# A change to a kernel

A Trainium2 kernel in Tile. Each change is traced through the code before it is run; then its result is given, and at the end why.

## The inputs

From the reference program:

~~~python
D_MODEL = 2048
BATCH = 1
SEQ = 128
DEPTH = 1
DEC_BATCH = 1
DEC_SEQ = 512
PAST_LEN = 128
GRID_W = 64
D_MIX = D_MODEL
D_A = D_MIX // 2
HEAD_A = 64
N_HEADS_A = D_A // HEAD_A
D_B = D_MIX - D_A
N_GROUPS_B = 8
HEAD_B = D_B // N_GROUPS_B
CHUNK = 128
DECAY_LORA = 64
A_LORA = 64
GATE_LORA = 160
C_SHIFT = 3 * D_A + DECAY_LORA + A_LORA + GATE_LORA
P_IN = C_SHIFT + 2 * D_B
D_FF = -(-8 * D_MODEL // (3 * 256)) * 256
RMS_EPS = 1e-6
GN_EPS = HEAD_A * 1e-5
LN_EPS = 1e-5
F32 = jnp.float32
kernel_name = 'hymba_rwkv7_gmlp_flow_step'
_drawn_inputs = setup_inputs
def setup_inputs(seed: int = 0) -> dict:
    key = jax.random.key(seed)
    ks = jax.random.split(key, 32)
    nrm = lambda k, shape, s: jax.random.normal(k, shape, F32) * s
    L = DEPTH
    return {
        'x_prompt': nrm(ks[0], (BATCH, SEQ, D_MODEL), 1.0),
        'x_sample': nrm(ks[1], (DEC_BATCH, DEC_SEQ, D_MODEL), 1.0),
        'state_rwkv': nrm(ks[2], (DEC_BATCH, DEPTH, 2, N_HEADS_A, HEAD_A, HEAD_A), 1.0),
        'c': nrm(ks[3], (DEC_BATCH, D_MODEL), 1.0),
        'c_ctx': nrm(ks[4], (D_MODEL,), 1.0),
        'w_mod': nrm(ks[5], (L, D_MODEL, 6 * D_MODEL), 0.5 * D_MODEL ** -0.5),
        'b_mod': nrm(ks[6], (L, 6 * D_MODEL), 0.02),
        'norm1_g': 1.0 + nrm(ks[7], (L, D_MODEL), 0.05),
        'w_in': nrm(ks[8], (L, D_MODEL, P_IN), D_MODEL ** -0.5),
        'mu_shift': jax.random.uniform(ks[9], (L, 4, C_SHIFT), F32, 0.0, 0.5),
        'w0': jax.random.uniform(ks[10], (L, 2, D_A), F32, -4.0, 1.0),
        'w2': nrm(ks[11], (L, 2, DECAY_LORA, D_A), 0.5 * DECAY_LORA ** -0.5),
        'a0': nrm(ks[12], (L, 2, D_A), 0.5),
        'a2': nrm(ks[13], (L, 2, A_LORA, D_A), 0.5 * A_LORA ** -0.5),
        'g2': nrm(ks[14], (L, GATE_LORA, D_A), GATE_LORA ** -0.5),
        'k_k': 0.85 + nrm(ks[15], (L, D_A), 0.05),
        'k_a': 1.0 + nrm(ks[16], (L, D_A), 0.05),
        'r_k': nrm(ks[17], (L, N_HEADS_A, HEAD_A), 0.1),
        'gn_w': 1.0 + nrm(ks[18], (L, N_HEADS_A, HEAD_A), 0.05),
        'gn_b': nrm(ks[19], (L, N_HEADS_A, HEAD_A), 0.02),
        'gmlp_ln_g': 1.0 + nrm(ks[20], (L, N_GROUPS_B, HEAD_B), 0.05),
        'gmlp_ln_b': nrm(ks[21], (L, N_GROUPS_B, HEAD_B), 0.02),
        'w_spatial': nrm(ks[22], (L, N_GROUPS_B, CHUNK, CHUNK), CHUNK ** -0.5),
        'b_spatial': 1.0 + nrm(ks[23], (L, N_GROUPS_B, CHUNK), 0.05),
        'w_out': nrm(ks[24], (L, D_MIX, D_MODEL), D_MIX ** -0.5),
        'norm2_g': 1.0 + nrm(ks[25], (L, D_MODEL), 0.05),
        'w_ffn_gate': nrm(ks[26], (L, D_MODEL, D_FF), D_MODEL ** -0.5),
        'w_ffn_up': nrm(ks[27], (L, D_MODEL, D_FF), D_MODEL ** -0.5),
        'w_ffn_down': nrm(ks[28], (L, D_FF, D_MODEL), D_FF ** -0.5),
        'final_norm_g': 1.0 + nrm(ks[29], (D_MODEL,), 0.05),
    }
def setup_inputs(seed=0):
    import zlib
    import numpy as np
    out = dict(_drawn_inputs(seed))
    spreads = {}
    factors = {'gn_w': 7.082,
     'gn_b': 21.765,
     'gmlp_ln_g': 7.976,
     'gmlp_ln_b': 31.368,
     'b_spatial': 7.773,
     'norm2_g': 4.023}
    for name, (base, spread) in spreads.items():
        noise = np.random.default_rng([zlib.crc32(name.encode()), seed]).standard_normal(out[name].shape)
        drawn = base * np.exp(spread * noise) if base else spread * noise
        out[name] = __import__('jax').numpy.asarray(drawn.astype(out[name].dtype))
    for name, factor in factors.items():
        out[name] = (out[name] * factor).astype(out[name].dtype)
    return out
~~~

## The kernel

This version passes the check below. Parts that the changes do not touch are left out, as marked.

~~~python
import itertools
import math
from contextlib import ExitStack
import concourse.bass as bass
import concourse.tile as tile
from concourse import mybir
from concourse.masks import make_identity
from concourse._compat import with_exitstack
F32 = mybir.dt.float32
F32R = mybir.dt.float32r
BF16 = mybir.dt.bfloat16
AF = mybir.ActivationFunctionType
ALU = mybir.AluOpType
AX = mybir.AxisListType
PSUM = bass.MemoryType.PSUM
DRAM = bass.MemoryType.DRAM
P = 128
D = 2048
KB = D // P
T = 640
NT = T // P
HALF = T // 2
CH = 64
NCH = T // CH
LAT = 512
SEG = ((0, LAT, 0), (LAT, T, 1))
LATC = [0, 1, 2, 3, 4, 5, 6, 7]
CTXC = [8, 9]
DA = 1024
NPAIR = DA // P
CSH = 3360
DFF = 5632
NFF = DFF // P
RMS_EPS = 1e-6
GN_EPS = 64 * 1e-5
LN_EPS = 1e-5
LEAD = 2
AMIN = 1.5
ADIV = 12.0
RAW = 4
SMIN = 3.0
GRAN = (1, 3)
SDIV = 9.0
HOLD = 68
WAIT = 20
SUBST = 4.6
MODR = 15.5
TOGETHER = 2
PATIENCE = 2.0
SLACK = 1.0
NREC = 8
CHK = (3, 3, 4, 4, 4, 4)
POOLK = (3,)
LAG = 4
LAST_LAG = 3
ROWO = 4
RAWB = 13
# ... lines 58 to 63 stand in the diff
GC0 = math.sqrt(2.0 / math.pi)
GC1 = 0.044715
C_MU = 0
C_MU2 = 96
C_MU3 = 104
C_W0 = 108
C_A0 = 124
C_KK = 140
C_KA = 148
C_RK = 156
C_GW = 164
C_GB = 172
C_N1 = 180
C_N2 = 196
NPRM = 212
F_R, F_G, F_X, F_Z, F_T, REC = 0, 128, 256, 384, 512, 576
class Op:
    RATE = {"tensor_tensor_scan": 2.1, "memset": 0.85, "tensor_scalar": 0.52, "tensor_scalar_mul": 0.52,
            "tensor_scalar_max": 1.0, "tensor_copy": 0.52}
    @staticmethod
    def run_of(x):
        n = 1
        for step, count in reversed(list(x.ap)[1 if x.space != DRAM else 0:]):
            if step != n:
                break
            n *= count
        return n
    def __init__(self, eng, name, fn, args, kw):
        ap = lambda x: hasattr(x, "tensor")
        self.eng, self.run = eng, lambda: fn(*args, **kw)
        outs = [x for x in (kw.get("out", args[0] if args else None), kw.get("accum_out")) if ap(x)]
        rest = [x for k, x in [*enumerate(args), *kw.items()] if ap(x) and not any(x is y for y in outs)]
        self.writes, self.reads = {x.tensor.name for x in outs}, {x.tensor.name for x in rest}
        self.stored = {x.tensor.name for x in outs if x.space == DRAM}
        n = max(math.prod(x.shape[1:]) for x in outs + rest)
        self.bytes, self.tiling = 0, None
        if name == "dma_start":
            run = min(self.run_of(x) for x in (outs[0], args[1]))
            self.bytes = 4 * math.prod(outs[0].shape) * min(4.0, max(1.0, 64 / run))
            self.cost = 0.5 if eng == "SP" else 0.65
        elif eng == "DVE":
            self.cost = 0.16 + 1e-3 * n * self.RATE.get(name, 1.03)
        elif eng == "ACT":
            self.cost = 0.2 + 0.83e-3 * n + 0.09 * any(ap(kw.get(k)) for k in ("scale", "bias"))
        elif eng == "POOL":
            self.cost = 0.05 + 1e-3 * n if name == "memset" else 0.2 + 0.185 * n
        else:
            lhs, rhs = args[1], args[2]
            q = lambda m: 32 if m <= 32 else 64 if m <= 64 else P
            self.tiling = (q(lhs.shape[0]), q(lhs.shape[1])) if name == "matmul" else (P, P)
            n = math.prod(rhs.shape[1:])
            share = P * P // (self.tiling[0] * self.tiling[1])
            least = {1: 0.108, 4: 0.05, 16: 0.016}[share] if self.tiling != (P, 32) else 0.08
            self.cost = max(least, (n / 2400 + 0.0133 if rhs.dtype == F32R else n / 1200) / share)
class Kept:
    def __init__(self, pool, bufs=1):
        self.pool, self.bufs, self.past = pool, bufs, {}
    def tile(self, shape, dtype, name, tag=None, bufs=None):
        kw = dict(tag=tag) if tag else {}
        t = self.pool.tile(shape, dtype, name=name, **kw, **({"bufs": bufs} if bufs else {}))
        old = self.past.setdefault(tag or name, [])
        old.append(t.tensor.name)
        if len(old) > (bufs or self.bufs):
            PRED[t.tensor.name] = old[-1 - (bufs or self.bufs)]
        return t
PRED = {}
class Deferred:
    def __init__(self, eng, engine):
        self.eng, self.engine = eng, engine
    def __getattr__(self, name):
        fn = getattr(self.engine, name)
        return lambda *args, **kw: Op(self.eng, name, fn, args, kw)
class Ring:
    def __init__(self, pool, tag, bufs):
        self.pool, self.tag, self.bufs, self.live = pool, tag, bufs, []
    def free(self):
        while self.live and self.live[0][1]:
            self.live.pop(0)
        return len(self.live) < self.bufs
    def tile(self, shape, dtype, name):
        assert self.free()
        t = self.pool.tile(shape, dtype, tag=self.tag, name=name, bufs=self.bufs)
        self.live.append([t, False])
        return t
# ... lines 148 to 161 left out
    def tile(self, shape, dtype, name):
        tag = self.idle.pop(0)
        t = self.pool.tile(shape, dtype, tag=tag, name=name)
        self.busy[id(t)] = tag, t
        return t
# ... lines 167 to 173 left out
    def tile(self, shape, dtype, name, tag=None, **kw):
        t = dict(tag=tag) if tag else {}
        return self.of.get(tag or name, self.rest).tile(shape, dtype, name=name, **t, **kw)
# ... lines 177 to 270 left out
def flow_step(ctx: ExitStack, tc, x_prompt, x_sample, state_rwkv, c, c_ctx, w_mod, b_mod,
# ... lines 272 to 275 left out
    V, S, G, TE = nc.vector, nc.scalar, nc.gpsimd, nc.tensor
# ... lines 277 to 297 left out
    V.tensor_tensor_scan(out=mask[:, CH:P], data0=ones16, data1=I2, initial=0.0,
                         op0=ALU.mult, op1=ALU.add)
# ... lines 300 to 305 left out
    G.memset(mhalf, -0.5)
# ... lines 307 to 310 left out
    def rsqrt(out, in_):
        return G.tensor_tensor(out=out, in0=in_, in1=bcast(mhalf, in_), op=ALU.pow)
    prm = cp.tile([P, NPRM], F32, name="prm")
    modc = {g: cp.tile([P, KB, 2], F32, name=f"modc{g}") for g in (2, 3, 4, 5)}
    cT = cb.tile([P, 2 * KB + 32], F32, name="cT")
    bcols = cb.tile([P, 4, KB], F32, name="bcols")
    d_o = dp.tile([KB, P, T], F32, name="d_o")
    d_x1 = dp.tile([KB, P, T], F32, name="d_x1")
# ... lines 319 to 335 left out
    def mod_cols(pspool, ms, out, tag="pt"):
        pt = pspool.tile([P, 4, P], F32, tag=tag, name="ptm")
        for cb in range(4):
            TE.transpose(pt[:, cb, :], ms[:, cb * P:(cb + 1) * P], ident)
# ... lines 340 to 344 left out
    def win(ps, kbs, hi, lo, hf, start, stop):
        s = slice(HALF * hf, HALF * hf + HALF)
        for k, kb in enumerate(kbs):
            TE.matmul(ps, hi[:, k, :], h_hi[:, kb, s], start=start and k == 0, stop=False)
            TE.matmul(ps, hi[:, k, :], h_lo[:, kb, s], start=False, stop=False)
            TE.matmul(ps, lo[:, k, :], h_hi[:, kb, s], start=False, stop=stop and kb == kbs[-1])
# ... lines 351 to 367 left out
    with ExitStack() as ph:
        ph.enter_context(tc.manual_schedule(engines={mybir.EngineType.PE, mybir.EngineType.Pool}))
        p0 = ph.enter_context(tc.tile_pool(name="p0", bufs=1))
# ... lines 371 to 387 left out
        V.tensor_scalar(th0, th0, 0.5, 0.5, op0=ALU.mult, op1=ALU.add)
        V.tensor_mul(crow, crow, th0)
        pc = ps0.tile([P, 4, P], F32, tag="pt", name="pc")
        TE.transpose(pc[:, 0, 0:32], crow, ident[0:32, 0:32])
        G.memset(cT, 0.0)
        cT3 = cT[:, 0:2 * KB].rearrange("p (k v) -> p k v", v=2)
# ... lines 394 to 396 left out
        TE.transpose(pp[:, 0, 0:112], rowC, ident[0:112, 0:112])
        bmod = p0.tile([P, 2, KB], F32, name="bmod")
# ... lines 399 to 402 left out
        xnT = p0.tile([P, KB, T], F32, name="xnT")
        ss, rs = (p0.tile([P, NT], F32, name=n) for n in ("ss", "rs"))
        for t in range(NT):
            xt, c1 = xall[:, t, :], slice(t, t + 1)
            S.activation(junk, xt, AF.Square, accum_out=ss[:, c1])
            V.tensor_scalar(ss[:, c1], ss[:, c1], 1.0 / D, RMS_EPS, op0=ALU.mult, op1=ALU.add)
            rsqrt(rs[:, c1], ss[:, c1])
            V.tensor_scalar_mul(xt, xt, rs[:, c1])
        def turn_x(t):
            for q in range(4):
                pt = ps0.tile([P, 4, P], F32, tag="pt", name="ptx")
                for b in range(4):
                    TE.transpose(pt[:, b, :], xall[:, t, (4 * q + b) * P:(4 * q + b + 1) * P], ident)
# ... lines 416 to 418 left out
        G.memset(rowB, 0.0)
        G.memset(rowA, 0.0)
        nA = C_W0
        def rows():
            for m in range(4):
                G.dma_start(rowA[C_MU + 24 * m:C_MU + 24 * m + 24, :],
                                  mu_shift[0, m, 0:3072].rearrange("(r p) -> r p", p=P))
                G.dma_start(rowA[C_MU2 + 2 * m:C_MU2 + 2 * m + 2, :],
                                  mu_shift[0, m, 3072:3328].rearrange("(r p) -> r p", p=P))
                G.dma_start(rowA[C_MU3 + m:C_MU3 + m + 1, 0:32], mu_shift[0, m:m + 1, 3328:3360])
            for off, src in ((C_W0, w0[0].rearrange("d (r p) -> (d r) p", p=P)),
# ... lines 430 to 436 left out
                G.dma_start(rowB[off - nA:off - nA + src.shape[0], :], src)
        def params():
            pp = ptE.tile([P, 4, P], F32, tag="ptE", name="pp")
            TE.transpose(pp[:, 0, :], rowA, ident)
            TE.transpose(pp[:, 1, :], rowB, ident)
# ... lines 442 to 444 left out
        mc = p0.tile([P, 2, KB, 2], F32, name="mc")
        SEGS = (range(0, 2), range(2, 4), range(4, 8), range(8, 12), range(12, 16))
        def modulation(g, kbs):
# ... lines 448 to 451 left out
            for q in range(n):
# ... lines 453 to 455 left out
                for i in range(rows):
                    k = 2 * (rows * q + i)
                    TE.matmul(pm[32 * (i % 4):32 * (i % 4) + 2, 0:n * P], cT[:, k:k + 2], wt[:, i, :],
# ... lines 459 to 464 left out
            for cb in range(n):
                TE.transpose(pt[:, cb, :], ms[:, cb * P:(cb + 1) * P], ident)
# ... lines 467 to 474 left out
        def products(kbs):
            n, first, last = len(kbs), kbs[0] == 0, kbs[-1] == KB - 1
# ... lines 477 to 500 left out
                hf = p0b.tile([P, T], F32, name="hf")
# ... lines 502 to 513 left out
        h_hi = hpool.tile([P, KB, T], F32R, tag="h_hi", name="h_hi")
        h_lo = hpool.tile([P, KB, T], F32R, tag="h_lo", name="h_lo")
# ... lines 516 to 519 left out
        for before, kbs in zip(SEGS, SEGS[1:]):
# ... lines 521 to 607 left out
    oV, oS, oG, oT, oQ = (Deferred(*x) for x in (("DVE", V), ("ACT", S), ("POOL", G), ("PE", TE), ("SP", nc.sync)))
# ... lines 609 to 638 left out
        for hf in range(2):
# ... lines 640 to 670 left out
    def take_k(pr, p, read):
# ... lines 672 to 678 left out
        sq = bk.tile([P, T], F32, tag="t1", name="sqk", bufs=2)
        yield oS.activation(sq, nkk, AF.Square)
        yield slots.free
        pn = slots.tile([P, NT, 2], F32, "pN")
        yield [oT.matmul(pn[:, t, :], sq[:, t * P:(t + 1) * P], bones[:, 0:P:CH], start=True, stop=True) for t in range(NT)]
# ... lines 684 to 687 left out
        rb = bp.tile([P, NT, 2, CH], F32, tag="t2", name="rb", bufs=1)
# ... lines 689 to 698 left out
        for d in range(2):
# ... lines 700 to 715 left out
            L = bp.tile([P, T], F32, tag="t2", name="L", bufs=1)
# ... lines 717 to 831 left out
    def gelu2(xx, g):
        ring = g >= 7
        if ring:
            yield prw.free
            sq = prw.tile([P, T], F32, "praw")
        else:
            sq = bp.tile([P, T], F32, tag="u2", name="gq", bufs=1)
        yield oS.activation(sq, xx, AF.Square)
        yield oV.tensor_scalar(sq, sq, GC1, 1.0, op0=ALU.mult, op1=ALU.add)
        yield oV.tensor_mul(sq, sq, xx)
        yield oS.activation(sq, sq, AF.Tanh, scale=GC0)
        yield oV.scalar_tensor_tensor(out=xx, in0=sq, scalar=1.0, in1=xx, op0=ALU.add, op1=ALU.mult)
        if ring:
            prw.done(sq)
    vts = [None] * 8
    def take_gv(vv, g, read):
# ... lines 848 to 865 left out
        sq = bp.tile([P, NT, P], F32, tag="u2", name="gsq", bufs=1)
        yield oS.activation(sq, vt, AF.Square)
        va = gs.tile([P, NT], F32, name="gva")
        yield oV.tensor_reduce(out=va, in_=sq, axis=AX.X, op=ALU.add)
# ... lines 870 to 898 left out
    G.memset(A1_, 0.0)
    G.memset(TB, 0.0)
# ... lines 901 to 988 left out
    def mod_all():
        n = 0
        for g in (2, 4, 3, 5):
            for kb in range(KB):
# ... lines 993 to 996 left out
                yield [oT.matmul(pmod[32 * j:32 * j + 2, :], cT[:, 2 * kb:2 * kb + 2], quad[:, j, :],
                                start=(kb == 0), stop=(kb == KB - 1), tile_position=(0, 32 * j)) for j in range(4)]
# ... lines 999 to 1030 left out
        for hf in range(2):
# ... lines 1032 to 1056 left out
    def wides():
        for n in range(N0, len(pieces)):
# ... lines 1059 to 1063 left out
            for hf in range(2):
# ... lines 1065 to 1068 left out
                for k in range(4):
                    kb = 4 * q + k
                    three = [oT.matmul(halves[hf], hi[:, k, :], h_hi[:, kb, s], start=(kb == 0), stop=False),
                             oT.matmul(halves[hf], hi[:, k, :], h_lo[:, kb, s], start=False, stop=False),
                             oT.matmul(halves[hf], lo[:, k, :], h_hi[:, kb, s], start=False, stop=(kb == KB - 1))]
# ... lines 1074 to 1120 left out
        def tile(shape, dtype, tag, name):
            pool = xau if tag in UPPER else xal
            return pool.tile(shape, dtype, tag=tag, name=name)
    UPPER = [f"x1_{m}" for m in range(6)] + ["rs2"]
    x1T = [xap.tile([P, T], F32, tag=f"x1_{m}", name="x1T") for m in reversed(range(KB))][::-1]
# ... lines 1126 to 1145 left out
    def wout(m, q):
# ... lines 1147 to 1149 left out
        for hf in range(2):
            s = slice(HALF * hf, HALF * hf + HALF)
            for k in range(4):
                kb = 8 + 4 * q + k
                TE.matmul(halves[hf], hi[:, k, :], o_hi[kb][:, s], start=(k == 0), stop=False)
                TE.matmul(halves[hf], hi[:, k, :], o_lo[kb][:, s], start=False, stop=False)
                last_w[0] = done_m[m, q] = TE.matmul(halves[hf], lo[:, k, :], o_hi[kb][:, s], start=False, stop=(k == 3))
                yield 0.4
            add_out(m, halves, hf)
    def add_out(m, halves, hf=None):
# ... lines 1160 to 1166 left out
    with ExitStack() as ph:
        sm = ph.enter_context(tc.tile_pool(name="sm", bufs=2))
        rw = ph.enter_context(tc.tile_pool(name="rw", bufs=1))
        pws = ph.enter_context(tc.tile_pool(name="pws", bufs=2, space=PSUM))
        pu = ph.enter_context(tc.tile_pool(name="pu", bufs=1, space=PSUM))
        po = ph.enter_context(tc.tile_pool(name="po", bufs=1, space=PSUM))
        py = ph.enter_context(tc.tile_pool(name="py", bufs=1, space=PSUM))
# ... lines 1174 to 1176 left out
        gr = rw.tile([P, T], F32, tag="sq", name="gr")
# ... lines 1178 to 1210 left out
        def swap(src):
            ps = pws.tile([P, 2, CH], F32, tag="ws", name="swap")
            for d in range(2):
                for h in range(2):
                    TE.matmul(ps[hsl(h), d, :], src[hsl(h), d, :], I2[hsl(h), :], start=True, stop=True)
# ... lines 1216 to 1218 left out
        def recur(p):
# ... lines 1220 to 1227 left out
            def outputs():
# ... lines 1229 to 1231 left out
                def states(e, r, ST, **kw):
                    for d in range(2):
                        for h in range(2):
                            TE.matmul(ys[d][hsl(h), e, :], r[hsl(h), d, F_R + CH:F_R + P], ST[hsl(h), d, :], **kw)
                def chunk(e, r, **kw):
                    for d in range(2):
                        for h in range(2):
                            TE.matmul(ys[d][hsl(h), e, :], r[:, d, F_G + CH * h:F_G + CH * h + CH],
# ... lines 1240 to 1254 left out
            for step in range(len(LATC)):
# ... lines 1256 to 1259 left out
                for e, (ctx_, ST) in enumerate(act):
                    r = recs[p, ctx_, step]
                    if ST is not None:
                        for d in range(2):
                            for h in range(2):
                                TE.matmul(ws[osl(h), e, d, :], r[hsl(h), d, F_R:F_R + CH], ST[hsl(h), d, :],
# ... lines 1266 to 1276 left out
                for e, ((ctx_, ST), W) in enumerate(zip(act, Ws)):
                    r = recs[p, ctx_, step]
                    for d in range(2):
                        for h in range(2):
                            q = osl(h)
                            TE.matmul(both[q, e, d, :], r[q, d, F_T:F_T + CH],
# ... lines 1283 to 1289 left out
                ss, made = pws.tile([P, 2, 2, CH], F32, tag="ws", name="s_ps"), []
                for e, ch in enumerate(act):
# ... lines 1292 to 1302 left out
                    for d in range(2):
                        for h in range(2):
                            TE.matmul(ss[hsl(h), e, d, :], r[:, d, F_X + CH * h:F_X + CH * h + CH],
                                      r[:, d, F_Z + CH * h:F_Z + CH * h + CH], start=True, stop=True)
                    made.append((e, ch, ge, SG))
                for e, ch, ge, SG in made:
                    SN = sm.tile([P, 2, CH], F32, tag="ST", name="SN", bufs=10)
                    for d in range(2):
                        if SG is None:
                            V.tensor_scalar_mul(SN[:, d, :], ss[:, e, d, :], ge[:, d])
                        else:
                            V.scalar_tensor_tensor(out=SN[:, d, :], in0=ss[:, e, d, :], scalar=ge[:, d], in1=SG[:, d, :],
# ... lines 1315 to 1320 left out
        def finish(p):
# ... lines 1322 to 1330 left out
            def centred(d):
                y, ys = u.Y[:, d], u.ys[:, d]
                G.tensor_scalar(ys, ys, 1.0 / CH, None, op0=ALU.mult)
                for (a, b) in hv:
                    G.tensor_tensor(out=y[:, a:b], in0=y[:, a:b], in1=bc(ys[:, a:b], b - a), op=ALU.subtract)
            def squares(d):
                y, ys = u.Y[:, d], u.ys[:, d]
                sq = rw.tile([P, NCH, CH], F32, tag="sq", name="sq")
                for (a, b) in hv:
                    S.activation(sq[:, a:b], y[:, a:b], AF.Square)
                    V.tensor_reduce(out=ys[:, a:b], in_=sq[:, a:b], axis=AX.X, op=ALU.add)
            def power(d):
                ys = u.ys[:, d]
                G.tensor_scalar(ys, ys, 1.0 / CH, GN_EPS, op0=ALU.mult, op1=ALU.add)
                rsqrt(ys, ys)
            def scaled(d):
                y, ys = u.Y[:, d], u.ys[:, d]
                for (a, b) in hv:
                    G.tensor_tensor(out=y[:, a:b], in0=y[:, a:b], in1=bc(ys[:, a:b], b - a), op=ALU.mult)
                    if d:
                        G.tensor_tensor(out=y[:, a:b], in0=y[:, a:b], in1=u.Y[:, 0, a:b], op=ALU.add)
# ... lines 1352 to 1371 left out
            for (a, b) in hv:
                yield
                ps = po.tile([P, 5, CH], F32, tag="g", name="pO")
                for cc in range(a, b):
                    for h in range(2):
                        TE.matmul(ps[hsl(h), cc - a, :], u.Y[hsl(h), 1, cc, :], I2[hsl(h), :], start=True, stop=True)
# ... lines 1378 to 1380 left out
            for hf in range(2):
# ... lines 1382 to 1385 left out
                for i, (l, r) in enumerate(four):
                    TE.matmul(ps, l, r[:, s], start=i == 0, stop=i == 3)
# ... lines 1388 to 1391 left out
        def wout_b():
            for q in range(2):
# ... lines 1394 to 1396 left out
                for m in range(KB):
# ... lines 1398 to 1404 left out
                    for n, c in enumerate(wout(m, q)):
                        if q == 0 and n in (2, 6):
                            t0, t1 = ((0, 4), (4, 5))[n // 4]
                            ps = po.tile([P, 4, P], F32, tag="g", name="pxT")
                            for t in range(t0, t1):
                                TE.transpose(ps[:, t - t0, :], xc[:, t, :], ident)
# ... lines 1411 to 1429 left out
                next(gate, None)
            if hop == OFF * nxt and nxt < NPAIR:
                act.append((nxt, recur(nxt)))
                nxt += 1
            for p, gen in sorted(act, key=lambda x: 2 - (hop - OFF * x[0]) % 3):
                if next(gen, None) is None:
                    act.remove((p, gen))
                    ends.append((p, finish(p)))
            m3.run(m3.left / (hops - hop - WTAIL))
        assert not act
        for kb in range(ends[0][0]):
            o_load(kb)
        while ends:
            for x in list(ends):
                if next(x[1], 0) == 0:
                    ends.remove(x)
                    o_load(x[0])
            m3.run(1.2)
        m3.drain()
    cbx.close()
    xcx, xdx, gux = ExitStack(), ExitStack(), ExitStack()
    dh = ctx.enter_context(tc.tile_pool(name="dh", bufs=1))
    gu = gux.enter_context(tc.tile_pool(name="gu", bufs=2))
    xdp = xdx.enter_context(tc.tile_pool(name="xdp", bufs=1))
    X = {}
    t1, t2 = slice(0, HALF), slice(HALF, T)
    PORD = (1, 2, 3, 7, 5, 6, 4)
    def xpool(i, j):
        return xep if i < 3 and j < 4 else xcp if j < 4 else xdp
    JORD = (6, 7, 0, 1, 2, 3, 4, 5)
    SPARE = ["rs2"] + [f"x1_{m}" for m in (15, 0, 8, 1, 9, 2, 10, 3, 11, 4, 12)]
    def operand(i, j, src):
        m = JORD.index(j)
        if i in (3, 6, 7) and m >= 4:
            x = xap.tile([P, 2, HALF], F32R, tag=SPARE[3 * (m - 4) + (3, 7, 6).index(i)], name="xo")
        else:
            k = m if i in (3, 6, 7) else j
            x = xpool(i, k).tile([P, 2, HALF], F32R, tag=f"xo{i}_{k}", name="xo")
        S.copy(x[:, 0, :], src)
        V.tensor_sub(x[:, 1, :], src, x[:, 0, :].bitcast(F32))
        X[i, j] = x
    rs = rsp.tile([P, T], F32, tag="rs2", name="rs2")
    def first_half(j):
        for kb in (j, j + 8):
            x = x1T[kb]
            G.tensor_tensor(out=x[:, t1], in0=x[:, t1], in1=rs[:, t1], op=ALU.mult)
            V.tensor_scalar(x[:, t1], x[:, t1], modc[4][:, kb, 0:1], modc[3][:, kb, 0:1], op0=ALU.mult, op1=ALU.add)
        operand(1, j, x1T[j][:, t1])
        operand(2, j, x1T[j + 8][:, t1])
    ORDER = tuple(f for p in range(NFF // 2) for f in (p, p + NFF // 2))
    PLAIN = ((0, 0, (0,)), (1, 0, (0,)), (0, 1, (0,)), (1, 1, (0, 1)), (0, 1, (1,)), (0, 0, (1,)), (1, 0, (1,)))
    PW, READY, gus = [], [], [gu, dh]
    def load_plain():
        for n, q, _ in PLAIN:
            for w, k0 in ((w_ffn_gate, 0), (w_ffn_gate, 8), (w_ffn_up, 0), (w_ffn_up, 8)):
                pool, bufs = (gus[0], RAWB) if gus else (st, 3)
                raw = pool.tile([P, 4, P], F32, tag="raw", name="raw", bufs=bufs)
                f, r0 = ORDER[n], (k0 + 4 * q) * P
                nc.sync.dma_start(raw, w[0, r0:r0 + 512, f * P:f * P + P].rearrange("(k p) n -> p k n", p=P))
                PW.append(raw)
                yield
    first = load_plain()
    turn4 = itertools.cycle(range(4))
    def parts(raw, nk=4):
        pool, kw = (gus[-1], dict(bufs=1)) if gus and next(turn4) == 3 else (st, {})
        hi = pool.tile([P, 4, P], F32R, tag="hi", name="hi", **kw)
        lo = pool.tile([P, 4, P], F32R, tag="lo", name="lo", **kw)
        S.copy(hi[:, 0:nk], raw[:, 0:nk])
        V.tensor_sub(lo[:, 0:nk], raw[:, 0:nk], hi[:, 0:nk].bitcast(F32))
        return hi, lo
    with ExitStack() as ph:
        np_ = ph.enter_context(tc.tile_pool(name="np", bufs=2))
        pss = ph.enter_context(tc.tile_pool(name="pss", bufs=1, space=PSUM))
        pb2 = ph.enter_context(tc.tile_pool(name="pb2", bufs=2, space=PSUM))
        ones = np_.tile([P, P], F32, name="ones", bufs=1)
        V.memset(ones, 1.0)
        V.tensor_scalar_add(modc[4], modc[4], 1.0)
        V.tensor_tensor(out=modc[4], in0=modc[4],
                        in1=prm[:, C_N2:C_N2 + KB].unsqueeze(2).to_broadcast([P, KB, 2]), op=ALU.mult)
        ss = [pss.tile([P, HALF], F32, name=f"ss{hf}") for hf in range(2)]
# ... lines 1510 to 1516 stand in the diff
                S.activation(rs[:, s], rs[:, s], AF.Sqrt)
                V.reciprocal(rs[:, s], rs[:, s])
        def fetched_w():
            for n in range(4 * KB):
                raw = st.tile([P, 4, P], F32, tag="raw", name="raw", bufs=3)
                m, q = divmod(n % (2 * KB), 2)
                nc.sync.dma_start(raw, w_out[0, 4 * q * P:(4 * q + 4) * P, m * P:(m + 1) * P].rearrange("(k p) n -> p k n", p=P))
                pool, kw = (np_, dict(bufs=1)) if n % 4 == 3 else (st, {})
                hi = pool.tile([P, 4, P], F32R, tag="hi", name="hi", **kw)
                lo = pool.tile([P, 4, P], F32R, tag="lo", name="lo", **kw)
                S.copy(hi, raw)
                V.tensor_sub(lo, raw, hi.bitcast(F32))
                yield hi, lo
        pieces_w = fetched_w()
        soon = [next(pieces_w) for _ in range(2)]
        for hf in range(2):
            s = slice(HALF * hf, HALF * hf + HALF)
            for m in range(KB):
                pool = pbig if m % 2 == 0 else pb2
                ps = pool.tile([P, HALF], F32, tag="big", name="big")
                for q in range(2):
                    hi, lo = soon.pop(0)
                    soon.extend(itertools.islice(pieces_w, 1))
                    for k in range(4):
                        kb = 4 * q + k
                        TE.matmul(ps, hi[:, k, :], o_hi[kb][:, s], start=(kb == 0), stop=False)
                        TE.matmul(ps, hi[:, k, :], o_lo[kb][:, s], start=False, stop=False)
                        TE.matmul(ps, lo[:, k, :], o_hi[kb][:, s], start=False, stop=(kb == 7))
                if hf and m == KB - 1:
                    for _ in range(3):
                        next(first)
                if len(sqs) > hf:
# ... lines 1549 to 1557 stand in the diff
            READY.append(parts(PW.pop(0)))
        while sqs:
            stats()
    obx.close()
    xcp = xcx.enter_context(tc.tile_pool(name="xcp", bufs=1, side="right"))
# ... lines 1563 to 1569 stand in the diff
            operand(i, j, x[:, t2])
    def sums(j):
        a11, a21, a12, a22 = x1T[j][:, t1], x1T[j][:, t2], x1T[j + 8][:, t1], x1T[j + 8][:, t2]
        s3 = gu.tile([P, HALF], F32, tag="s3", name="s3")
        V.tensor_sub(s3, a11, a21)
        operand(7, j, s3)
        V.tensor_add(a21, a21, a22)
        V.tensor_sub(a11, a21, a11)
        operand(6, j, a11)
        V.tensor_sub(a12, a12, a11)
        operand(3, j, a12)
    pP = ctx.enter_context(tc.tile_pool(name="pP", bufs=8, space=PSUM))
    hooks, lag = [], [LAG]
    def tick():
        while len(hooks) > lag[0]:
            hooks.pop(0)()
    def combined(out, a, b, nk=4):
        for o, p, q in zip(out, a, b):
            G.tensor_tensor(out=o[:, 0:nk], in0=p[:, 0:nk], in1=q[:, 0:nk], op=ALU.subtract)
    CP, DONE = {}, {}
    def plain(e):
        n, q, hs = PLAIN[e]
        for u in range(2):
            for b in range(2):
                hi, lo = READY.pop(0)
                next(loads, None)
                if PW:
                    READY.append(parts(PW.pop(0)))
                elif len(ahead) < 2:
                    ahead.append(parts(WB[2, "11", len(ahead)]))
                for h in hs:
                    if (n, u, h) not in CP:
                        CP[n, u, h] = pP.tile([P, 512], F32, tag="P", name="C")[:, 0:HALF]
                    ps, i = CP[n, u, h], ((1, 2), (5, 4))[h][b]
                    for k in range(4):
                        xk = X[i, 4 * q + k]
                        m = DONE.get((n, u, h), 0)
                        DONE[n, u, h] = m + 3
                        TE.matmul(ps, hi[:, k, :], xk[:, 0, :], start=m == 0, stop=False)
                        TE.matmul(ps, hi[:, k, :], xk[:, 1, :], start=False, stop=False)
                        TE.matmul(ps, lo[:, k, :], xk[:, 0, :], start=False, stop=m == 45)
    def plain_out(n, h):
        if h == 0:
            acts.append(xap.tile([P, T], F32, tag=f"x1_{6 + n}", name="act"))
        pa, dst = tmp("pa"), acts[n][:, (t1, t2)[h]]
        S.activation(pa, CP[n, 0, h], AF.Silu)
        V.tensor_mul(dst, pa, CP[n, 1, h])
        if h == 0:
            nc.sync.dma_start(d_op[0, n], dst)
    def first_blocks():
        plain(0)
        plain(1)
        for j in range(4, 8):
            second_half(j)
        plain(2)
        plain(3)
        for j in range(4):
            second_half(j)
        for j in JORD[:2]:
            sums(j)
        for n in range(2):
            plain_out(n, 0)
        plain(4)
        plain(5)
        for j in JORD[2:4]:
            sums(j)
        plain(6)
        for j in JORD[4:]:
            sums(j)
        for n in range(2):
            plain_out(n, 1)
        for j in JORD:
            operand(5, j, x1T[j][:, t2])
        stores(0)
    def fresh(i):
        return pP.tile([P, 512], F32, tag="P", name=f"P{i}")[:, 0:HALF], False
    ahead = []
    def seven(b11, b12, b21, b22, x, hook, nk=4, bank=fresh, last=True, then=()):
        def combine(out, a, b):
            combined(out, a, b, nk)
# ... lines 1650 to 1659 left out
        for o, i in enumerate(PORD):
            ps, filled = bank(i)
            nq = len(b11)
            for q in range(nq):
# ... lines 1664 to 1669 left out
                for k in range(nk):
                    xk = x(i, 4 * q + k)
                    f, l = q == 0 and k == 0 and not filled, q == nq - 1 and k == nk - 1 and last
                    TE.matmul(ps, hi[:, k, :], xk[:, 0, :], start=f, stop=False)
                    TE.matmul(ps, hi[:, k, :], xk[:, 1, :], start=False, stop=False)
                    TE.matmul(ps, lo[:, k, :], xk[:, 0, :], start=False, stop=l)
# ... lines 1676 to 1698 left out
    def load_ops(c):
# ... lines 1700 to 1711 left out
        def part(i):
            for k, n, t in got[i]:
                for q in range(n):
                    XD[i, k + q] = x = new(i, k + q)
                    S.copy(x[:, 0, :], t[:, q, :])
                    (G if (k + q) in POOLK else V).tensor_tensor(out=x[:, 1, :], in0=t[:, q, :],
# ... lines 1718 to 1752 left out
    def stores(p):
        a, b = acts
        a11, a21, a12, a22 = a[:, t1], a[:, t2], b[:, t1], b[:, t2]
        s3 = gu.tile([P, HALF], F32, tag="s3", name="s3", bufs=2)
        put = lambda i, src: nc.sync.dma_start(d_op[p, i - 1], src)
        G.tensor_tensor(out=s3, in0=a11, in1=a21, op=ALU.subtract)
        put(7, s3)
        G.tensor_tensor(out=a21, in0=a21, in1=a22, op=ALU.add)
        whole.append((p, 4, a22))
        G.tensor_tensor(out=a11, in0=a21, in1=a11, op=ALU.subtract)
        put(6, a11)
        whole.append((p, 5, a21))
        G.tensor_tensor(out=a12, in0=a12, in1=a11, op=ALU.subtract)
# ... lines 1766 to 1779 left out
    class Gate:
        def __init__(self, f):
            self.f, self.ps = f, {}
        def __call__(self, o, p):
# ... lines 1784 to 1792 left out
            elif o == 4:
                self.act = act = (gu.tile([P, T], F32, tag="act3", name="act", bufs=1) if f % 3 == 2 else
                                  xap.tile([P, T], F32, tag=f"x1_{6 + f % 3}", name="act"))
                S.copy(act[:, t2], ps[5])
                V.tensor_add(act[:, t1], ps[3], act[:, t2])
            elif o == 5:
# ... lines 1799 to 1803 left out
                V.tensor_add(act[:, t2], act[:, t2], pq)
# ... lines 1805 to 1840 left out
    dn = ctx.enter_context(tc.tile_pool(name="dn", bufs=1))
# ... lines 1842 to 1865 left out
    class Last:
# ... lines 1867 to 1873 left out
        def __call__(self, o, p):
# ... lines 1875 to 1883 left out
            elif o == 4:
                act = self.cs[1]
                S.copy(act[:, t2], ps[5])
                V.tensor_add(act[:, t1], ps[3], act[:, t2])
            elif o == 5:
# ... lines 1889 to 1892 left out
                V.tensor_add(act[:, t2], act[:, t2], pq)
                self.out(1, 0)
            elif o == 6:
                nc.sync.dma_start(acc[:, n, 5 * HALF:5 * HALF + 256],
                                  final_norm_g[n * 256:(n + 1) * 256].partition_broadcast(P))
                V.tensor_add(self.cs[0][:, t2], ps[4], self.tp[:, 1])
# ... lines 1899 to 1901 left out
        def rows(self):
            n, cs = self.n, self.cs
            for q0 in (0, 2, 4):
                nt = min(2, NT - q0)
                pr = pP.tile([P, 2, 256], F32, tag="P", name="prd")
                for t in range(nt):
                    for m in range(2):
                        TE.transpose(pr[:, t, m * P:(m + 1) * P], cs[m][:, (q0 + t) * P:(q0 + t + 1) * P], ident)
# ... lines 1910 to 1917 left out
    def filled(n, i):
        k = fill.index((n, i))
        for m, j in fill[k:k + 2]:
            if (m, j) not in banks:
                banks[m, j] = ps = fresh(j)[0]
                x = XD[1, 0][:, 0, :]
                TE.matmul(ps, x[:, 0:P], x, start=True, stop=False)
# ... lines 1925 to 1930 left out
        final, turn, after = c == NC - 1, s % 8 == 7 and c < NC - 1, s % 8 == 0 and c > 0
# ... lines 1932 to 1970 left out
    rs = dn.tile([P, NT], F32, name="rse")
    V.tensor_reduce(out=rs, in_=sse, axis=AX.X, op=ALU.add)
    V.tensor_scalar(rs, rs, 1.0 / D, RMS_EPS, op0=ALU.mult, op1=ALU.add)
    rsqrt(rs, rs)
    fg = acc[:, :, 5 * HALF:5 * HALF + 256]
    for t in range(NT):
        for h in range(2):
            out = fin.tile([P, 4, 256], F32, tag=f"out{h}", name="out")
            src, f = (ap[:, 4 * h:4 * h + 4] for ap in (acc[:, :, t * 256:(t + 1) * 256], fg))
            if t == 1 or t == 3:
                S.activation(out, src, AF.Copy, scale=rs[:, t:t + 1])
                G.tensor_tensor(out=out, in0=out, in1=f, op=ALU.mult)
            else:
                V.scalar_tensor_tensor(out=out, in0=src, scalar=rs[:, t:t + 1], in1=f, op0=ALU.mult, op1=ALU.mult)
# ... lines 1985 to 2010 left out
~~~

## The check

Each version is built for the chip and then run in the instruction-level simulator with its race detector on. The run must end, and the outputs must be finite and agree with the reference within bounds. A version can fail by a data race, a semaphore race, a deadlock, NaN or inf, wrong values, a read of memory that it has not written, or a refusal by the build. The simulator fills memory that was never written with NaN and refuses most reads of bytes that still belong to an earlier tile. Tile gives a tile its slot at its first write; tiles of one tag take their slots in the order in which the code first writes them, while other ready work may be reordered; a deadlock over slots is found when the kernel is built.

## Change 1, to the kernel above

~~~diff
--- before.py
+++ after.py
@@ -58,6 +58,7 @@
 WTAIL = -12
 OFF = 8
 MB = 6
+ADDED = KB - 2
 KCOST = 35.0
 GORD = (0, 1, 1, 2, 2, 3, 3, 8)
 KAP = math.exp(-0.5)
@@ -1510,7 +1511,7 @@
         sqs = []
         def stats():
             hf, m, sq = sqs.pop(0)
-            TE.matmul(ss[hf], ones, sq, start=(m == 0), stop=(m == KB - 1))
+            TE.matmul(ss[hf], ones, sq, start=(m == ADDED - 1), stop=(m == KB - 1))
             if m == KB - 1:
                 s = slice(HALF * hf, HALF * hf + HALF)
                 V.tensor_scalar(rs[:, s], ss[hf], 1.0 / D, RMS_EPS, op0=ALU.mult, op1=ALU.add)
@@ -1549,9 +1550,14 @@
                     stats()
                 add_out(m, [ps, ps], hf)
                 nc.sync.dma_start(d_x1[m][:, s], x1T[m][:, s])
-                sq = np_.tile([P, HALF], F32, tag="sq2", name="sq2", bufs=3)
+                if m == 0:
+                    total = np_.tile([P, HALF], F32, tag="sqs", name="sqs", bufs=1)
+                sq = total if m == 0 else np_.tile([P, HALF], F32, tag="sq2", name="sq2", bufs=2)
                 S.activation(sq, x1T[m][:, s], AF.Square)
-                sqs.append((hf, m, sq))
+                if 0 < m < ADDED:
+                    G.tensor_tensor(out=total, in0=total, in1=sq, op=ALU.add)
+                if m >= ADDED - 1:
+                    sqs.append((hf, m, total if m < ADDED else sq))
                 if hf and m % 2:
                     first_half(m // 2)
         for _ in range(2):
@@ -1563,7 +1569,7 @@
     def second_half(j):
         for kb, i in ((j, 5), (j + 8, 4)):
             x = x1T[kb]
-            V.tensor_tensor(out=x[:, t2], in0=x[:, t2], in1=rs[:, t2], op=ALU.mult)
+            G.tensor_tensor(out=x[:, t2], in0=x[:, t2], in1=rs[:, t2], op=ALU.mult)
             for (lo, hi, v) in ((HALF, LAT, 0), (LAT, T, 1)):
                 S.activation(x[:, lo:hi], x[:, lo:hi], AF.Identity, scale=modc[4][:, kb, v:v + 1],
                              bias=modc[3][:, kb, v:v + 1])
~~~

### Trace

1. The diff, hunk by hunk.
   - Constants: `ADDED = KB - 2` is new, which is 14 because KB = 2048 / 128 = 16.
   - `stats()`: the `start` flag of the ones-matmul into `ss[hf]` moves from m = 0 to m = ADDED - 1 = 13. `stop` stays at m = 15.
   - The projection loop: a tile `total` (tag `sqs`, bufs 1) takes the square of m = 0. Tag `sq2` goes from 3 buffers to 2. Squares 1 to 13 are added into `total` on GpSimd. `sqs` receives an entry only for m = 13, 14 and 15.
   - `second_half`: the multiply of `x[:, t2]` by `rs[:, t2]` moves from VectorE to GpSimd.

2. Arithmetic of the new sum. At m = 0 `total` holds x0². For m = 1 to 13 (`0 < m < ADDED`) it gains one square each, so after m = 13 it holds 14 squares. The entries are (hf, 13, total), (hf, 14, sq) and (hf, 15, sq). The ones-matmul sums over partitions and the three products accumulate, giving all 16 blocks once. The mean square is therefore the intended one, up to rounding order.

3. Flags in PSUM. Is the first matmul into each `ss[hf]` the one with `start`? Entries leave by `pop(0)` in the order 13, 14, 15; `start=(m == ADDED - 1)` is true at 13 and `stop` at 15. `ss0` and `ss1` are separate tiles of a PSUM pool, and the Trainium skill's PSUM page makes the clear cover one bank only, so the group of one half cannot clear the other's if each has its own bank. Two live tiles do not share one. The flags hold.

4. Operands of the new GpSimd instructions. `total`, `sq`, `x` and `rs` are all fp32 SBUF tiles of [128, 320] slices; none is in PSUM, which GpSimd cannot reach. `x1T` and `rs` already feed a GpSimd multiply in `first_half`, with the same shapes. Legal.

5. Space. Tag `sq2` loses one buffer of 320 × 4 = 1280 bytes per partition, and tag `sqs` gains one of 1280 bytes. The pool `np` does not grow.

6. When does `stats()` run? The guard is `if len(sqs) > hf:` followed by `stats()`, ahead of `add_out` and the append. Half 0 by hand:
   - m = 0 to 12: the list is empty, 0 > 0 is false, and nothing is appended.
   - m = 13: the list is empty at the guard; (0,13) is appended.
   - m = 14: 1 > 0, so (0,13) is popped; (0,14) is appended.
   - m = 15: 1 > 0, so (0,14) is popped; (0,15) is appended.
   The half ends with `sqs = [(0,15)]`, as the kernel before the change also ended it.

7. Half 1, where the guard is `len(sqs) > 1`.
   - m = 0: length 1, no pop. Nothing is appended now, since 0 is not at least 13; previously (1,0) was appended here.
   - m = 1: length 1, no pop. Previously the length was 2 and (0,15) was popped here.
   - m = 2 to 12: length 1 each time, no pop, no append.
   - m = 13: length 1, no pop; (1,13) is appended and the length becomes 2.
   - m = 14: 2 > 1, so (0,15) is popped at last; (1,14) is appended.
   - m = 15: (1,13) is popped; (1,15) is appended.
   The closing `while sqs: stats()` drains (1,14) and (1,15).

8. What depends on the pop of (0,15)? Inside `stats()` the block `if m == KB - 1:` holds `V.tensor_scalar(rs[:, s], ss[hf], ...)`, the Sqrt and the reciprocal. For hf = 0 the slice is columns 0 to 319, which is `t1`. So `rs[:, t1]` is written only when (0,15) is popped, now at half 1, m = 14.

9. Who reads `rs[:, t1]` first? The line `if hf and m % 2: first_half(m // 2)` still runs at every odd m of half 1. `first_half` does `G.tensor_tensor(out=x[:, t1], in0=x[:, t1], in1=rs[:, t1], op=ALU.mult)`. First trip, m = 1: `first_half(0)` reads it for kb 0 and 8. Middle trip, m = 7: `first_half(3)`. m = 13: `first_half(6)`. All seven stand in the code ahead of the write at m = 14. Only `first_half(7)` at m = 15 follows it.

10. Could another write reach that tile earlier? `rs = rsp.tile([P, T], F32, tag="rs2", name="rs2")` is made just before `first_half`, and the printed lines up to the loop contain no memset of it or other write under that name. The tag `rs2` occurs in `UPPER` for an earlier pool helper, but any bytes written there belong to another tile. `stats()` for half 0 is the sole writer of `t1`. Can reordering save it? Dependencies follow code order: the later write of `rs[:, t1]` is a write after those reads and must stay behind them. So the read meets a tile with no first write, hence no slot of its own contents, on every schedule.

11. Remaining places. With `sq2` at two buffers, the (0,15) square stays live until half 1, m = 14, while 12 further `sq2` tiles are asked for. One slot remains to turn over, since each tile is released after its GpSimd add; if slots were handed out in strict rotation this could stall, but the printed lines do not decide that. `total` for half 1 waits for the (0,13) matmul, issued at half 0, m = 14, so that closes. `second_half` runs in `first_blocks`, after `while sqs` has written `rs[:, t2]`; moving it to GpSimd changes the engine only, and Tile places the wait.

12. Weighing. The sum, flags, operands and space hold. The certain fault is the emptied queue: with no entries for m = 0 to 12, the guard of half 1 holds back (0,15) for 14 trips, while `first_half` keeps its old timing and reads `rs[:, t1]` from m = 1. A slot stall over `sq2` is only possible. The forecast is a failure by a read of bytes that this tile never wrote; NaN in the output would be the consequence if that read were let through.

Verdict before the run: it reads memory that it has not written, or goes out of bounds (chance of passing: 3 in 100).

### Result

The version read memory that it had not written, or went out of bounds.

~~~text
RuntimeError: Attempt to read data for sbuf tensor rs2_18993 (id: 1850) accessed memory that's potentially conflicting with
  - XT_12669 (line 124, id: 1238)
  - XT_12710 (line 124, id: 1245)
~~~

## Trying a fix

Steps 7 to 9 found this fault. The message names the tensor `rs2_18993`, the tile `rs` of tag `rs2`, and two `XT` tensors whose bytes it may conflict with: `rs[:, t1]` is read at half 1, m = 1, ahead of its write at m = 14. The repair must pop (0, 15) earlier.

~~~diff
--- before.py
+++ after.py
@@ -1547,5 +1547,5 @@
                     for _ in range(3):
                         next(first)
-                if len(sqs) > hf:
+                if sqs:
                     stats()
                 add_out(m, [ps, ps], hf)
~~~

Half 1 now pops (0, 15) at m = 0, so `rs[:, t1]` is written before `first_half(0)` at m = 1. Half 0 keeps its pops. In half 1, (1, 13) leaves at m = 14, (1, 14) at m = 15 and (1, 15) in the closing loop, so the flags keep their order. The early pop also frees the square before the two `sq2` buffers turn over. A left-out line or the GpSimd multiply in `second_half` could still hide a second fault, which seems unlikely. Chance of passing: 90 in 100.

The patched version passed the check.

The pass confirms that popping (0, 15) at half 1, m = 0, cures the fault, though the patched version was not run on a chip. In half 1 the patch gives up the extra trip that the old guard left between an entry and its pop; half 0 pops as before. The run did not test the `sq2` count or the GpSimd multiply in `second_half` alone. The printed code shows no second place to mend.

## Why change 1 failed

The rule is that a read must follow, in code order, the write that it needs, because dependencies follow that order. Before the change, (1, 0) was appended at half 1, m = 0, so m = 1 met two entries and popped (0, 15) ahead of `first_half(0)`.

By the code a chip would be harmed too: 14 of the 16 blocks' `t1` columns would be scaled by stale bytes.

The trace in hindsight. Steps 6 to 9 decided it: the guard run by hand in both halves, then the writer of `rs[:, t1]` set against its seven early `first_half` calls. Those counts hold.

Step 11 is false in "12 further `sq2` tiles are asked for": m = 1 to 13 makes 13 before the pop at m = 14. Step 12 is false in "NaN in the output would be the consequence": the bytes still belonged to earlier tiles, so stale data would be read.

Step 11's slot stall rested on how slots turn over, which no printed line shows. The failing run reached a read, so no slot deadlock was found at build. The patched version pops (0, 15) at half 1, m = 0, before the first `sq2` tile of that half, and lacks that doubt.

To carry over. When a change appends fewer entries to a work queue whose popping depends on its length, rerun the guard trip by trip across the loop boundary. Check that the pop which writes a shared tile still precedes every reader whose timing follows the loop index.
